# A change to a kernel

A Trainium2 kernel in raw Bass. Each change is traced through the code before it is run; then its result is given, and at the end why.

## The inputs

From the reference program:

~~~python
D_MODEL = 1024
BATCH = 1
SEQ = 512
DEPTH = 1
DEC_BATCH = 8
DEC_SEQ = 8
PAST_LEN = 2048
PAGE_SIZE = 128
A_GROUPS = ((128, 1), (512, 4), (2048, 16))
A_N_GROUPS = 3
A_HEADS = 8
A_HEAD_DIM = 64
A_WIDTH = A_HEADS * A_HEAD_DIM
A_STEPS = 128
A_BLOCK = 128
B_CHUNK = 128
B_GROUPS = 8
B_WIDTH = D_MODEL
B_GROUP_DIM = B_WIDTH // B_GROUPS
MOE_GROUPS = 4
MOE_EXPERTS_PER_GROUP = 4
MOE_EXPERTS = MOE_GROUPS * MOE_EXPERTS_PER_GROUP
MOE_TOP_K = 2
MOE_HIDDEN = 512
EPS = 1e-6
IN_COLS = 3 * A_N_GROUPS * A_WIDTH + 2 * B_WIDTH + 2 * D_MODEL
kernel_name = 'hybrid_dilated_attn_sgu_hmoe_step'
_drawn_inputs = setup_inputs
def setup_inputs(seed: int = 0) -> dict:
    key = jax.random.key(seed)
    ks = iter(jax.random.split(key, 40))
    def nrm(shape, scale):
        return jax.random.normal(next(ks), shape, jnp.float32) * scale
    L, D = DEPTH, D_MODEL
    x_prompt = nrm((BATCH, SEQ, D), 1.0)
    x_sample = nrm((DEC_BATCH, DEC_SEQ, D), 1.0)
    cache_kv_w128 = nrm((L, DEC_BATCH, min(A_GROUPS[0][0], PAST_LEN), 2, A_HEADS, A_HEAD_DIM), 1.0)
    cache_kv_w512 = nrm((L, DEC_BATCH, min(A_GROUPS[1][0], PAST_LEN), 2, A_HEADS, A_HEAD_DIM), 1.0)
    cache_kv_w2048 = nrm((L, DEC_BATCH, min(A_GROUPS[2][0], PAST_LEN), 2, A_HEADS, A_HEAD_DIM), 1.0)
    c_prompt = nrm((BATCH, D), 1.0)
    c_sample = nrm((DEC_BATCH, D), 1.0)
    return {
        'x_prompt': x_prompt,
        'x_sample': x_sample,
        'cache_kv_w128': cache_kv_w128,
        'cache_kv_w512': cache_kv_w512,
        'cache_kv_w2048': cache_kv_w2048,
        'c_prompt': c_prompt,
        'c_sample': c_sample,
        'w_ada': nrm((L, D, 6 * D), 0.5 * D ** -0.5),
        'b_ada': nrm((L, 6 * D), 0.02),
        'norm1_g': 1.0 + nrm((L, D), 0.05),
        'norm2_g': 1.0 + nrm((L, D), 0.05),
        'w_in': nrm((L, D, IN_COLS), D ** -0.5),
        'sgu_ln_g': 1.0 + nrm((L, B_WIDTH), 0.05),
        'sgu_ln_b': nrm((L, B_WIDTH), 0.02),
        'sgu_w': jnp.tril(nrm((L, B_GROUPS, B_CHUNK, B_CHUNK), B_CHUNK ** -0.5)),
        'sgu_b': 1.0 + nrm((L, B_GROUPS, B_CHUNK), 0.1),
        'w_pa': nrm((L, A_WIDTH, D), A_WIDTH ** -0.5),
        'w_pb': nrm((L, B_WIDTH, D), B_WIDTH ** -0.5),
        'w_o': nrm((L, D, D), D ** -0.5),
        'w_route_group': nrm((L, D, MOE_GROUPS), D ** -0.5),
        'b_route_group': nrm((L, MOE_GROUPS), 0.01),
        'w_route_expert': nrm((L, MOE_GROUPS, D, MOE_EXPERTS_PER_GROUP), D ** -0.5),
        'b_route_expert': nrm((L, MOE_GROUPS, MOE_EXPERTS_PER_GROUP), 0.01),
        'w_gate': nrm((L, MOE_EXPERTS, D, MOE_HIDDEN), D ** -0.5),
        'w_up': nrm((L, MOE_EXPERTS, D, MOE_HIDDEN), D ** -0.5),
        'w_down': nrm((L, MOE_EXPERTS, MOE_HIDDEN, D), MOE_HIDDEN ** -0.5),
        'normf_g': 1.0 + nrm((D,), 0.05),
        'w_ada_final': nrm((D, 2 * D), 0.5 * D ** -0.5),
        'b_ada_final': nrm((2 * D,), 0.02),
    }
def setup_inputs(seed=0):
    import zlib
    import numpy as np
    out = dict(_drawn_inputs(seed))
    spreads = {}
    factors = {'cache_kv_w128': 5.943,
     'cache_kv_w512': 2.905,
     'norm2_g': 3.394,
     'sgu_ln_b': 2.753,
     'sgu_b': 4.274,
     'b_route_group': 8.0,
     'b_route_expert': 8.0,
     'cache_kv_w2048': 4.329}
    for name, (base, spread) in spreads.items():
        noise = np.random.default_rng([zlib.crc32(name.encode()), seed]).standard_normal(out[name].shape)
        drawn = base * np.exp(spread * noise) if base else spread * noise
        out[name] = __import__('jax').numpy.asarray(drawn.astype(out[name].dtype))
    for name, factor in factors.items():
        out[name] = (out[name] * factor).astype(out[name].dtype)
    return out
~~~

## The kernel

This version passes the check below. Parts that the changes do not touch are left out, as marked.

~~~python
from contextlib import ExitStack
import numpy as np
import concourse.bass as bass
from concourse import mybir
F32 = mybir.dt.float32
F32R = mybir.dt.float32r
U32 = mybir.dt.uint32
ALU = mybir.AluOpType
ACT = mybir.ActivationFunctionType
AX = mybir.AxisListType
P = 128
D = 1024
KD = D // P
SEQ, NB, NT = 512, 8, 8
NS = NB * NT
TILES = 5
ROWS = [P] * 4 + [NS]
TOK = SEQ + NS
# ... lines 19 to 23 left out
CH = 512
# ... lines 25 to 30 left out
SLOT = 4096
# ... lines 32 to 44 left out
    at = 0
# ... lines 46 to 115 left out
def copy_keys(tp, KT, kTs, wait_keys_read):
    def copy(eng, unit, b, x):
# ... lines 118 to 122 left out
        if tp.users[u] == "act":
            unit.activation(dst[:, :, STEPS:KEYS], new, ACT.Copy)
# ... lines 125 to 128 left out
        if tp.users[u] == "act":
            unit.activation(dst[:, :, 0:STEPS], src, ACT.Copy).then_inc(tp.done(u), 1)
# ... lines 131 to 137 left out
        self.users, self.first = [], {}
    def stage(self, name, uses, user):
        self.first[name] = len(self.users)
# ... lines 141 to 153 left out
def build(nc, t, out):
    ctx = ExitStack()
    with ctx:
# ... lines 157 to 163 left out
        WK0 = MIX0 + TILES * D
        KEPT0 = WK0 + WORK
# ... lines 166 to 182 left out
        def at(start, *shape):
            return shaped(arena[:, start:start + int(np.prod(shape))], shape)
        laid = {}
        def part(start, *shape):
            n = int(np.prod(shape))
            if (start, n) not in laid:
                laid[start, n] = nc.alloc_sbuf_tensor_at(f"part_{start}_{n}", [P, n], F32R, offset=base + 4 * start)
# ... lines 190 to 198 left out
        mix = at(MIX0, TILES, D)
# ... lines 200 to 203 left out
        mod = at(WK0, 3, 2, D)
        gain1 = at(WK0 + 4096, D)
        lng, lnb = at(WK0 + 5120, D), at(WK0 + 6144, D)
        x0 = at(WK0 + 7168, TILES, D)
        obT, obT_lo = parts(WK0, KEPT0, KD, TOK)
        sguw = at(WK0 + 12288, H, P)
        sguT = at(WK0 + 13312, H, P)
        sguTs = at(WK0 + 14336, H, NS)
        crow = at(MIX0, D)
        modrow = at(MIX0 + 1024, CH)
        modbias = at(MIX0 + 2048, CH)
        junk1 = at(MIX0 + 3072, D)
        qn = at(MIX0, TILES, CH)
        kn = at(MIX0 + 2560, TILES, CH)
        vn = at(MIX0 + 5120, 4, CH)
        qT = at(MIX0 + 7168, 4, SEQ)
        kT = at(MIX0 + 9216, 4, SEQ)
        scs = [at(MIX0, H, 2 * P), at(MIX0 + 11264, H, 2 * P)]
        pT = at(MIX0 + 13312, 2, H, P)
        abias = at(MIX0 + 15360, 2, H, P)
        oe = at(MIX0 + 17408, 2, OW)
        cT, row_a = at(KEPT0 + 4608, KD, 32), at(KEPT0 + 4864, CH)
        rowbias = at(MIX0 + 18976, 2, CH)
        KT = at(MIX0, KT_SLOTS, 4, KEYS)
        om = at(MIX0 + 5440, AW)
        pT01, pT2, pTn = at(MIX0 + 5952, 2, P), at(MIX0 + 6208, 2, P), at(MIX0 + 6464, P)
        ssc = at(MIX0 + 6592, 2, 3, KEYS)
        sbias = at(MIX0 + 7408, 3, KEYS)
        vnew = at(MIX0 + 7816, 2, AW)
        Qm = at(MIX0 + 8840, 2 * 2048 + 16)
        oin = at(MIX0 + 12960, 4, 3 * OW)
        pnew = at(MIX0 + 19296, 3 * NT)
        gain = at(WK0 + 6144, D)
        sga = at(WK0 + 7168, TILES, D)
        x1 = sga
        mixT, mixT_lo = hT, hT_lo
        gt_tmp = at(WK0 + 14336, CH)
        hrow = at(MIX0, TILES, D)
        junk = at(KEPT0 + 6 * CH, D)
        h2T = at(HT0, KD, TOK)
        wrt = stat[:, 340:500].rearrange("p (k n) -> p k n", k=KD)
        brt = stat[:, 312:332]
        snm, sden, sf = (stat[:, 512 + 6 * n:518 + 6 * n].rearrange("p (b g) -> p b g", b=2) for n in range(3))
        smin = stat[:, 530:532]
        gp, w1, w2 = (stat[:, 540 + 5 * n:545 + 5 * n] for n in range(3))
        rounds_f = stat[:, 560:561]
        rounds_u = stat[:, 561:562].bitcast(U32)
        tok_u = stat[:, 600:620].bitcast(U32).rearrange("p (k i a) -> p k i a", k=2, i=TILES)
        row_u = stat[:, 570:580].bitcast(U32).rearrange("p (k i) -> p k i", k=2)
        slot_u = stat[:, 580:584].bitcast(U32).rearrange("p (b n) -> p b n", b=2)
        dest_u = stat[:, 584:588].bitcast(U32).rearrange("p (b n) -> p b n", b=2)
        RT0 = KEPT0 + 6 * CH + D
        def rt(start, *shape):
            return at(RT0 + start, *shape)
        lg, eg = rt(0, TILES, 20), rt(100, TILES, 4)
        eq4, cand4, on_g, on_1, on_2 = (rt(120 + 20 * n, TILES, 4) for n in range(5))
        esel, esel2 = rt(220, TILES, 4), rt(240, TILES, 4)
        sc5, id5, e1m, e2m = (rt(260 + 5 * n, TILES) for n in range(4))
        pick, m1, m2, mask, place = (rt(280 + 80 * n, TILES, 16) for n in range(5))
        rowf = rt(680, 2, TILES)
        tmp5 = rt(690, TILES, 4, 4)
        MOE_SLOTS = 6
        TAIL0 = MOE_SLOTS * SLOT
        xg = at(TAIL0, 2, D)
# ... lines 268 to 273 stand in the diff
            return at(first, 4, CH), *parts(first + HALF, first, 4, CH)
        yg = at(4 * SLOT, TILES, 2, D)
        junk_end = at(4 * SLOT + TILES * 2 * D, D)
        sgubT, sgubTs = stat[:, 640:648], stat[:, 648:656]
        ss, rs, lnr = stat[:, 152:157], stat[:, 160:165], stat[:, 168:173]
        bns = stat[:, 176:236].rearrange("p (i n) -> p i n", i=TILES)
        mv = stat[:, 240:250].rearrange("p (i n) -> p i n", i=TILES)
        nmin = stat[:, 176:208].rearrange("p (i h) -> p i h", i=4)
        fw, fd = (stat[:, a:a + 96].rearrange("p (i g h) -> p i g h", i=4, g=3) for a in (312, 408))
        KV_OUTS = [4, 4 + 10, 4 + 10 + 10]
        const_in, x_in, c_in = sem("const_in"), sem("x_in"), sem("c_in")
        slot_in = [sem(f"slot_in{i}") for i in range(SLOTS)]
        mm_filled, mm_act, mm_dve = sem("mm_filled"), sem("mm_act"), sem("mm_dve")
        tp_filled, tp_act, tp_dve = sem("tp_filled"), sem("tp_act"), sem("tp_dve")
        act_step, dve_step, pool_step = sem("act_step"), sem("dve_step"), sem("pool_step")
        silu_done = sem("silu_done")
        hi_done, lo_done = sem("hi_done"), sem("lo_done")
        turned_hi = sem("turned_hi")
        row_out, mod_in = sem("row_out"), sem("mod_in")
        ada_read, ada_out = sem("ada_read"), sem("ada_out")
        rowbias_in = [sem(f"rowbias_in{n}") for n in range(2)]
        q_zero, gain_used = sem("q_zero"), sem("gain_used")
        bias_zero, mix_out, mix_back = sem("bias_zero"), sem("mix_out"), sem("mix_back")
        bias_in, rowbias_zero = sem("bias_in"), sem("rowbias_zero")
        o_out = [sem(f"o_out{i}") for i in range(2)]
        stat_set = sem("stat_set")
        gain_in, sq_done, var_done, sqrt_done, hn_done = (sem(n) for n in (
            "gain_in", "sq_done", "var_done", "sqrt_done", "hn_done"))
        sgu_in, ln_in, lnvar, lnsqrt, vn_done, vout = (sem(n) for n in (
            "sgu_in", "ln_in", "lnvar", "lnsqrt", "vn_done", "vout"))
        sb_in, pn_ready = sem("sb_in"), sem("pn_ready")
        vnew_in = [sem(f"vnew_in{i}") for i in range(2)]
        q_spread, kt_read, s_max, s_exp, p_ready = (sem(n) for n in (
            "q_spread", "kt_read", "s_max", "s_exp", "p_ready"))
# ... lines 308 to 313 stand in the diff
        at_filled, at_hi, at_lo, y0_filled, y1_filled, y0_out, y1_out, e_hi, e_lo = (sem(n) for n in (
            "at_filled", "at_hi", "at_lo", "y0_filled", "y1_filled", "y0_out", "y1_out", "e_hi", "e_lo"))
        sq3, var3, sqrt3, y_done, y_final = (sem(n) for n in ("sq3", "var3", "sqrt3", "y_done", "y_final"))
        yg_in = pair("yg_in")
        x2_done = sem("x2_done")
        pool_turn = sem("pool_turn")
        x1_in, x1_done, h2_done, rt_in, rt_exp_in, rt_exp, mask_done, rows_done, zero_out, tok_out = (
            sem(n) for n in ("x1_in", "x1_done", "h2_done", "rt_in", "rt_exp_in", "rt_exp", "mask_done", "rows_done",
                             "zero_out", "tok_out"))
        hn_scaled, vn_scaled = sem("hn_scaled"), sem("vn_scaled")
        y1_scaled = sem("y1_scaled")
        sq2, var2, sqrt2 = sem("sq2"), sem("var2"), sem("sqrt2")
        h2_out, xg_zero = sem("h2_out"), sem("xg_zero")
        kv_out, abias_in, scored, exped, oin_in, lse_dif, lse_exp, oc_done = (
            sem(n) for n in ("kv_out", "abias_in", "scored", "exped",
                             "oin_in", "lse_dif", "lse_exp", "oc_done"))
        mm = Ring([psum[:, b, :] for b in range(5)], mm_filled, mm_act, mm_dve)
        ada_bank = psum[:, 5, :]
        tp = Ring([psum[:, b, :] for b in (6, 7)], tp_filled, tp_act, tp_dve)
        tp.stage("c", 1, "dve")
        for s in range(2):
            mm.stage(f"shift{s}", 2, "act")
            mm.stage(f"scale{s}", 2, "dve")
        tp.stage("h", 2 * TILES, "dve")
        mm.stage("v", 2 * TILES, "act")
        tp.stage("sgu", 3, "dve")
        tp.stage("rep", 1, "dve")
        mm.stage("u", 2 * TILES, "act")
        mm.stage("sgu", 2 * TILES, "dve")
        tp.stage("ob", 2 * TILES, "dve")
        mm.stage("gb", 2 * TILES, "act")
        mm.stage("pb", 2 * TILES, "dve")
        GT = [(g, i, [i - 1, i] if g == 0 and i else [i]) for g in range(3) for i in range(4)]
        for g in range(3):
            if g == 0:
                mm.stage("q0", TILES, "act")
            mm.stage(f"k{g}", TILES, "dve")
            mm.stage(f"w{g}", TILES, "act")
            tp.stage(f"qk{g}", 2 * TILES, "act")
            for i in range(5):
                if i < 4:
                    mm.stage(f"s{g}{i}", 2 * len(GT[4 * g + i][2]), "dve")
                if i == 4 and g < 2:
                    mm.stage(f"q{g + 1}", TILES, "act")
                if i:
                    tp.stage(f"p{g}{i - 1}", 2 * len(GT[4 * g + i - 1][2]), "act")
                    mm.stage(f"o{g}{i - 1}", 1, "dve")
        PT_AT = 11
        KT_USER = ["act", "dve"] * 6 + ["act"]
# ... lines 363 to 385 left out
        modp, mods = dram("modp", (2, 3 * D)), dram("mods", (2, NS, 3 * D))
        mixd = dram("mixd", (TOK, D))
        h2d = dram("h2d", (TOK, D))
        yd = dram("yd", (2 * TOK + CAP, D))
# ... lines 390 to 406 left out
        def put_chunks(name, last, w, js, between=None):
            for j, pair_ in zip(js, last):
                for m, h in zip(pair_, halves(w, j)):
                    put(name, [m], h)
                    split[-1] = True
                    if between is not None:
# ... lines 413 to 418 left out
        def put_ada(G, count):
            w, _, col = ada[G]
            for _ in range(count):
# ... lines 422 to 468 left out
                eng.sem_inc(s, count)
        block = ctx.enter_context(nc.Block())
        def wait_slot_read(eng, n):
            last = slot_last[n]
            if isinstance(last, tuple):
                eng.wait_ge(ada_read if last[0] == "ada" else tp_filled, last[1] + 1)
            else:
                eng.wait_ge(mm_filled, last + 1)
        def wait_keys_read(eng, n):
            b, x = divmod(n, XT)
            quad = [x < x1_ for _, x1_ in QUADS].index(True)
            if quad == 3:
                eng.wait_ge(mm_filled, mm.first[f"ss{b}"] + 1)
            else:
                eng.wait_ge(kt_read, 3 * b + quad + 1)
        def store_rows(eng, G):
            eng.wait_ge(ada_out, G + 1)
            for j in range(4):
                r, at_ = 4 * (G - 1) + j, 32 * j
                cols = slice((r % 6) * CH, (r % 6 + 1) * CH)
                eng.dma_start(modp[r // 6:r // 6 + 1, cols], row_a[at_:at_ + 1, :]).then_inc(row_out, 16)
                eng.dma_start(mods[r // 6].rearrange("(b t) n -> b t n", t=NT)[:, :, cols],
                              row_a[at_ + 1:at_ + 9, :].unsqueeze(1).to_broadcast([NB, NT, CH])).then_inc(row_out, 16)
        @block.sync
        def _(sp):
            for n, src in enumerate(stream):
                if n >= SLOTS:
                    wait_slot_read(sp, n - SLOTS)
                if split[n]:
                    sp.dma_start(half_slot(n)[0], src).then_inc(slot_in[n % SLOTS], 16)
                else:
                    for part_, a in src if isinstance(src, list) else [(slice(0, src.shape[1]), src)]:
                        dst = slot(n).rearrange("p (k n) -> p k n", n=a.shape[-1])[:, part_, :]
                        sp.dma_start(dst, a).then_inc(slot_in[n % SLOTS], 16)
                for G in range(1, 4):
                    if n == S0[f"ada{G}"][-1] + SLOTS + 1:
                        store_rows(sp, G)
            def load(w, e, at_, h):
                src = w[bass.ds(e, 1)] if at_ < 4 else w[bass.ds(e, 1), :, h * CH:(h + 1) * CH]
                src = src.rearrange("a (k p) n -> p (a k) n", p=P)
                src = src[:, 4 * h:4 * h + 4, :] if at_ < 4 else src
                sp.dma_start(expert_half(at_ + h)[0], src).then_inc(half_in[at_ + h], 16)
            for at_ in range(4):
                last = max(n for n in range(N_SLOTS) if n % SLOTS == at_)
                wait_slot_read(sp, last)
                load(t[("w_gate", "w_up")[at_ // 2]][0], 0, at_ - at_ % 2, at_ % 2)
            sp.wait_ge(mm_filled, mm.first["rt"] + TILES)
            for h in range(2):
                load(t["w_down"][0], 0, 4, h)
            def next_pair(w, at_, read, n, e):
# ... lines 519 to 527 stand in the diff
                    one = (it % PAIRS) * 2 + 1 if par == 0 else ((it + 1) % PAIRS) * 2
                    two = ((it + 1) % PAIRS) * 2 + par
                    next_pair(t["w_up"][0], 2, UP_READ, n + 2, one)
                    next_pair(t["w_gate"][0], 0, GATE_READ, n + 2, two)
                    next_pair(t["w_down"][0], 4, DOWN_READ, n + 2, one)
            next_pair(t["w_up"][0], 2, UP_READ, rounds * E_ALL, E_ALL - 1)
            next_pair(t["w_down"][0], 4, DOWN_READ, rounds * E_ALL, E_ALL - 1)
        @block.gpsimd
        def _(pool):
            pool.dma_start(crow[0:1, :], t["c_prompt"]).then_inc(c_in, 16)
            pool.dma_start(crow[1:1 + NB, :], t["c_sample"]).then_inc(c_in, 16)
            pool.dma_start(cst[:, :], t["consts"]).then_inc(const_in, 16)
            pool.dma_start(x0[:, 0:4, :], t["x_prompt"][0].rearrange("(i p) d -> p i d", p=P)).then_inc(x_in, 16)
            pool.dma_start(x0[0:NS, 4, :], t["x_sample"].rearrange("b t d -> (b t) d")).then_inc(x_in, 16)
            pool.dma_start(gain1, t["norm1_g"].partition_broadcast(P)).then_inc(gain_in, 16)
            def load_biases(dst, G, signal):
                _, b, col = ada[G]
                for j in range(4):
                    c0 = col * ADA_COLS + j * CH
                    pool.dma_start(dst[32 * j:32 * j + 9, :], b[c0:c0 + CH].rearrange("(a n) -> a n", a=1
                                                                                     ).partition_broadcast(9)
                                   ).then_inc(signal, 16)
            def row_biases(G):
                if G == 1:
                    pool.memset(rowbias, 0.0).then_inc(rowbias_zero, 1)
                    pool.wait_ge(rowbias_zero, 1)
                if G == 3:
                    pool.wait_ge(ada_out, 2)
                load_biases(rowbias[:, (G - 1) % 2, :], G, rowbias_in[(G - 1) % 2])
            def load_modulation(norm):
                pool.wait_ge(row_out, 32 * (8, 12)[norm])
                for v, which in enumerate((2, 0, 1)):
                    cols = slice(v * D, (v + 1) * D)
                    pool.dma_start(mod[:, which, 0, :], modp[norm:norm + 1, cols].partition_broadcast(P)).then_inc(mod_in, 16)
                    pool.dma_start(mod[0:NS, which, 1, :], mods[norm, :, cols]).then_inc(mod_in, 16)
            pool.memset(modbias, 0.0).then_inc(bias_zero, 1)
            pool.wait_ge(bias_zero, 1)
            load_biases(modbias, 0, bias_in)
            pool.dma_start(slots_d, t["empty_slots"]).then_inc(zero_out, 16)
            pool.dma_start(tok_u.rearrange("p k i a -> p (k i a)"), t["token_places"]).then_inc(zero_out, 16)
            pool.wait_ge(zero_out, 32)
            pool.dma_start(sguw, t["sgu_w"][0].rearrange("g t s -> t g s")).then_inc(sgu_in, 16)
            pool.dma_start(stat[0:H, 384:512], t["sgu_b"][0]).then_inc(sgu_in, 16)
            pool.dma_start(lng, t["sgu_ln_g"].partition_broadcast(P)).then_inc(ln_in, 16)
            pool.dma_start(lnb, t["sgu_ln_b"].partition_broadcast(P)).then_inc(ln_in, 16)
            def add_shift(i, x, shift, scaled, done):
                n = ROWS[i]
                pool.wait_ge(scaled, i + 1)
                nc.gpsimd.tensor_tensor(x[0:n, :], x[0:n, :], shift[0:n, :], ALU.add).then_inc(done, 1)
            mm.wait_emptied(pool, mm.first["shift1"] + 1)
# ... lines 578 to 639 left out
            for i in range(TILES):
                pool.wait_ge(h2_done, i + 1)
                pool.dma_start(h2d[i * P:i * P + ROWS[i], :], hrow[0:ROWS[i], i, :]).then_inc(h2_out, 16)
            pool.wait_ge(gain_used, 1)
            pool.dma_start(gain, t["normf_g"].rearrange("(a n) -> a n", a=1).partition_broadcast(P)).then_inc(gain_in, 16)
            pool.wait_ge(h2_out, 16 * TILES)
# ... lines 646 to 658 left out
            def fetch(it, par, turned):
# ... lines 660 to 662 left out
                if turned is not None:
# ... lines 664 to 667 left out
            def scatter(row, after, par):
                pool.dma_start(dest_u[:, par, :], slots_d[bass.ds(row, CAP), :]).then_inc(dest_in[par], 16)
                pool.wait_ge(dest_in[par], after * 16)
                pool.wait_ge(y0_out, after * 2 + par)
                pool.wait_ge(y1_out, after * 2 + par)
                pool.wait_ge(y_out[1 - par], after * 16 if par == 0 else after * 16 + 16)
# ... lines 674 to 708 left out
        def _(pe):
# ... lines 710 to 722 left out
            def three_passes(out_, hi, lo, w_hi, w_lo, start, stop):
                nc.tensor.matmul(out_, hi, w_hi, start=start, stop=False)
                nc.tensor.matmul(out_, hi, w_lo, start=False, stop=False)
                last_product[0] = nc.tensor.matmul(out_, lo, w_hi, start=False, stop=stop)
# ... lines 727 to 738 left out
            def project(name, lhs, j, g=0, ada_from=None):
                for half in range(2):
                    for i in range(TILES):
                        half_product(name, lhs, j, g, half, i)
                    if ada_from is not None:
                        ada_step(g + 1, ada_from + half)
            def half_product(name, lhs, j, g, half, i):
                n = S0[name][2 * j + half]
                half_wait(n)
                _, w_hi, w_lo = half_slot(n)
# ... lines 749 to 751 left out
                for k in range(4):
                    hi, lo = ((x[:, 4 * half + k, SEQ:TOK] if i == 4 else perm(x[:, 4 * half + k, :], g, i))
                              for x in lhs)
                    three_passes(mm.bank(m)[0:ROWS[i], :], hi, lo, w_hi[:, k, :], w_lo[:, k, :],
# ... lines 756 to 999 left out
                    ins = nc.tensor.matmul(tp.bank(m)[:, 16 * i:16 * i + 16], c_("before") if own_tile else c_("ones"),
                                           mask[:, e, :], start=(e == 0), stop=last)
# ... lines 1002 to 1017 left out
            def hidden(par, bank, at_, h, split_to, done):
                pe.wait_ge(e_lo, split_to)
                _, w_hi, w_lo = expert_half(at_ + h)
# ... lines 1021 to 1029 left out
            def down(done, split_to):
                pe.wait_ge(at_lo, done)
                for c in range(2):
                    pe.wait_ge(e_lo, split_to + c)
                    pe.wait_ge((y0_out, y1_out)[c], done)
                    _, w_hi, w_lo = expert_half(4 + c)
# ... lines 1036 to 1042 left out
            hidden(0, GATE, 0, 0, 7, gate_read)
            hidden(0, GATE, 0, 1, 8, gate_filled)
            def expert(n, par, after):
                for c in range(2):
                    turn_tokens(1 - par, n + 1, after, c)
                hidden(par, UP, 2, 0, n * 6 + 9, up_read)
                hidden(par, UP, 2, 1, n * 6 + 10, up_filled)
                pe.wait_ge(x_lo, n * 2 + 4)
                pe.wait_ge(sg_done, n + 1)
                hidden(1 - par, GATE, 0, 0, n * 6 + 11, gate_read)
                turn_hidden(n + 1)
                hidden(1 - par, GATE, 0, 1, n * 6 + 12, gate_filled)
                down(n + 1, n * 6 + 13)
            expert(0, 0, 0)
            with pe.Fori(0, rounds * PAIRS - 1) as it:
                expert(it * 2 + 1, 1, it + 1)
                expert(it * 2 + 2, 0, it + 1)
# ... lines 1060 to 1065 left out
        def _(act):
# ... lines 1067 to 1071 left out
            def empty(ring, m, dst, n, func, scale=1.0, cols=CH, src=None):
                ring.wait_filled(act, m)
                nc.scalar.activation(dst, ring.bank(m)[0:n, 0:cols] if src is None else src, func,
                                     scale=scale).then_inc(ring.done(m), 1)
            parted = [0]
            def split_to(last):
                for n in range(parted[0], min(last + 1, N_SLOTS)):
                    if split[n]:
                        raw, hi, _ = half_slot(n)
                        act.wait_ge(slot_in[n % SLOTS], slot_total[n])
                        nc.scalar.activation(hi, raw, ACT.Copy).then_inc(hi_done, 1)
                    parted[0] = n + 1
            def turn_hi(first, u, n, dst):
                tp.wait_filled(act, first + u)
                nc.scalar.activation(dst, tp.bank(first + u)[:, 0:4 * n].rearrange("p (k n) -> p k n", k=4),
                                     ACT.Copy).then_inc(turned_hi, 1)
            def turn_in(first, u, n, dst):
                m = first + u
                empty(tp, m, dst, P, ACT.Copy, src=tp.bank(m)[:, 0:4 * n].rearrange("p (k n) -> p k n", k=4))
# ... lines 1091 to 1103 left out
            for s in range(2):
                w = (P, NS)[s]
                for j in range(2):
                    m = mm.first[f"shift{s}"] + j
                    empty(mm, m, mod[0:w, 0, s, j * CH:(j + 1) * CH], w, ACT.Copy)
# ... lines 1109 to 1138 left out
            def copy_q(g):
                for i in range(TILES):
# ... lines 1141 to 1143 left out
                    empty(mm, mm.first[f"q{g}"] + i, qn[0:n, i, :], n, ACT.Copy, scale=DH ** -0.5)
# ... lines 1145 to 1158 left out
            for g in range(3):
# ... lines 1160 to 1163 left out
                for i in range(TILES):
# ... lines 1165 to 1167 left out
                    ins = nc.scalar.activation(vn[:, i, :] if i < 4 else vs[0:NS, g, :], mm.bank(m)[0:n, :], ACT.Copy)
# ... lines 1169 to 1188 left out
            for b in range(NB + 2):
# ... lines 1190 to 1193 left out
                    for x in range(0, XT, 2):
                        key_copy(act, nc.scalar, b, x)
                if b >= 2:
                    u = tp.first[f"ot{b - 2}"]
                    tp.wait_filled(act, u)
                    nc.scalar.activation(oT[:, :, SEQ + (b - 2) * NT:SEQ + (b - 1) * NT],
                                         tp.bank(u)[:, 0:4 * NT].rearrange("p (j n) -> p j n", j=4),
                                         ACT.Copy).then_inc(tp_act, 1)
                if b < NB:
                    act.wait_ge(s_max, b + 1)
                    for g in range(3):
                        nc.scalar.activation(ssc[:, b % 2, g, :], ssc[:, b % 2, g, :], ACT.Exp,
                                             bias=snm[:, b % 2, g:g + 1],
                                             accum_out=sden[:, b % 2, g:g + 1])
                    nc.scalar.activation(sf[:, b % 2, :], sf[:, b % 2, :], ACT.Exp, scale=-1.0).then_inc(s_exp, 1)
                if b == 0:
                    act.wait_ge(lse_dif, 1)
                    nc.scalar.activation(fw, fw, ACT.Exp, scale=-1.0).then_inc(lse_exp, 1)
                if b == NB:
                    split_to(S0["ga1"][1])
                if b == 1:
                    act.wait_ge(row_out, 32 * 12)
                if 1 <= b <= 4:
                    turn_in(tp.first[f"o{b - 1}"], 0, P, oT[:, :, (b - 1) * P:b * P])
            split_to(S0["pa"][0])
            sigmoid_a(1)
            split_to(S0["wo"][2])
            for i in range(TILES):
                for half in range(2):
                    turn_hi(tp.first["mix"], 2 * i + half, ROWS[i],
                            mixT[:, 4 * half:4 * half + 4, i * P:i * P + ROWS[i]])
            split_to(S0["wo"][3])
            for i in range(TILES + 1):
                if i < TILES:
                    n = ROWS[i]
                    act.wait_ge(x1_done, i + 1)
                    if i:
                        act.wait_ge(sq2, i)
                    nc.scalar.activation(junk[0:n, :], x1[0:n, i, :], ACT.Square,
                                         accum_out=ss[0:n, i:i + 1]).then_inc(sq2, 1)
                if i:
                    act.wait_ge(var2, i)
                    nc.scalar.activation(rs[:, i - 1:i], rs[:, i - 1:i], ACT.Sqrt).then_inc(sqrt2, 1)
            for i in range(TILES):
                for half in range(2):
                    turn_in(tp.first["h2"], 2 * i + half, ROWS[i],
                            h2T[:, 4 * half:4 * half + 4, i * P:i * P + ROWS[i]])
            act.wait_ge(rt_exp_in, 1)
            nc.scalar.activation(eg, eg, ACT.Exp).then_inc(rt_exp, 1)
            act.wait_ge(rt_exp_in, 2)
            nc.scalar.activation(w2, w2, ACT.Exp).then_inc(rt_exp, 1)
            rounds = rounds_of(act)
            def high(at_, loads):
                raw, hi, _ = expert_half(at_)
                act.wait_ge(half_in[at_], loads)
                nc.scalar.activation(hi, raw, ACT.Copy).then_inc(e_hi, 1)
            def tokens_high(par, n, c):
                act.wait_ge(x_filled, n * 2 + c + 1)
                nc.scalar.activation(xgT[:, par, 4 * c:4 * c + 4, :],
                                     psum[:, c, :].rearrange("p (k n) -> p k n", k=4), ACT.Copy).then_inc(x_hi, 1)
            def hidden_high(done):
                act.wait_ge(at_filled, done)
                nc.scalar.activation(acT, psum[:, 4, :].rearrange("p (k n) -> p k n", k=4), ACT.Copy).then_inc(at_hi, 1)
            def silu(n):
                act.wait_ge(gate_filled, n + 1)
                nc.scalar.activation(sg, psum[:, 2, :], ACT.Silu).then_inc(sg_done, 1)
            def result(par, done, after):
                act.wait_ge(y_out[par], after * 16)
                for c, (filled, out_) in enumerate(((y0_filled, y0_out), (y1_filled, y1_out))):
                    act.wait_ge(filled, done + 1)
                    nc.scalar.activation(yb[:, par, c * CH:(c + 1) * CH], psum[:, 5 + c, :], ACT.Copy).then_inc(out_, 1)
            prime(act, 1, y0_out, y1_out)
            prime(act, 6, e_hi)
            for at_ in range(4):
                high(at_, 16)
# ... lines 1269 to 1279 stand in the diff
                high(2, n * 16 + 32)
# ... lines 1281 to 1287 stand in the diff
            last = rounds * E_ALL
            high(4, last * 16)
            high(5, last * 16)
            hidden_high(last)
            result(1, last, rounds * PAIRS)
            for i in range(TILES + 1):
                if i < TILES:
                    n = ROWS[i]
                    act.wait_ge(yg_in[i % 2], 16 * (i // 2 + 1))
                    nc.scalar.activation(yg[0:n, i, 0, :], yg[0:n, i, 0, :], ACT.Copy,
                                         scale=w1[0:n, i:i + 1]).then_inc(y1_scaled, 1)
                if i:
                    n = ROWS[i - 1]
                    act.wait_ge(x2_done, i)
                    if i > 1:
                        act.wait_ge(sq3, i - 1)
                    nc.scalar.activation(junk_end[0:n, :], x1[0:n, i - 1, :], ACT.Square,
                                         accum_out=ss[0:n, i - 1:i]).then_inc(sq3, 1)
                    act.wait_ge(var3, i)
                    nc.scalar.activation(rs[0:n, i - 1:i], rs[0:n, i - 1:i], ACT.Sqrt).then_inc(sqrt3, 1)
        @block.vector
        def _(dve):
            steps = [0]
            def own(ins):
                steps[0] += 1
                ins.then_inc(dve_step, 1)
                dve.wait_ge(dve_step, steps[0])
            V = nc.vector
            parted, turned_by_act = [0], [0]
            def split_to(last):
                for n in range(parted[0], min(last + 1, N_SLOTS)):
                    if split[n]:
                        raw, hi, lo = half_slot(n)
                        dve.wait_ge(hi_done, halves_to[n])
                        V.tensor_tensor(lo, raw, hi, ALU.subtract).then_inc(lo_done, 1)
                    parted[0] = n + 1
            def turn_lo(first, u, n, hi, lo):
                turned_by_act[0] += 1
                dve.wait_ge(turned_hi, turned_by_act[0])
                V.tensor_tensor(lo, tp.bank(first + u)[:, 0:4 * n].rearrange("p (k n) -> p k n", k=4), hi,
                                ALU.subtract).then_inc(tp_dve, 1)
            def turn_tile_lo(name, i, hi, lo):
                for half in range(2):
                    ks, cols = slice(4 * half, 4 * half + 4), slice(i * P, i * P + ROWS[i])
                    turn_lo(tp.first[name], 2 * i + half, ROWS[i], hi[:, ks, cols], lo[:, ks, cols])
            V.memset(stat[:, 152:256], 1.0).then_inc(stat_set, 1)
            dve.wait_ge(stat_set, 1)
            own(V.memset(cT, 0.0))
            m = tp.first["c"]
# ... lines 1337 to 1340 left out
            V.tensor_scalar(rs, ss, 1.0 / D, EPS, ALU.mult, ALU.add).then_inc(var_done, 1)
# ... lines 1342 to 1600 left out
            def variance(i):
                dve.wait_ge(sq2, i + 1)
                V.tensor_scalar(rs[:, i:i + 1], ss[:, i:i + 1], 1.0 / D, EPS, ALU.mult, ALU.add).then_inc(var2, 1)
# ... lines 1604 to 1638 left out
                n = ROWS[i]
                m = mm.first["rt"] + i
                mm.wait_filled(dve, m)
                V.tensor_tensor(lg[0:n, i, :], mm.bank(m)[0:n, 0:20], brt[0:n, :], ALU.add).then_inc(mm_dve, 1)
            mm.wait_emptied(dve, mm.first["rt"] + TILES - 1)
            iota4 = c_("iota")[:, 0:4].unsqueeze(1).to_broadcast([P, TILES, 4])
            def wide(a):
                return a.unsqueeze(2).to_broadcast([P, TILES, 4])
            def first_best(values, best, onehot):
                own(V.tensor_reduce(best, values, AX.X, ALU.max))
                own(V.tensor_tensor(eq4, values, wide(best), ALU.is_equal))
                own(V.scalar_tensor_tensor(out=cand4, in0=eq4, scalar=-99.0, in1=iota4, op0=ALU.mult, op1=ALU.add))
                own(V.tensor_reduce(id5, cand4, AX.X, ALU.min))
                own(V.tensor_scalar(id5, id5, 99.0, None, ALU.add))
                own(V.tensor_tensor(onehot, iota4, wide(id5), ALU.is_equal))
            first_best(lg[:, :, 0:4], sc5, on_g)
            V.tensor_tensor(eg, lg[:, :, 0:4], wide(sc5), ALU.subtract).then_inc(rt_exp_in, 1)
            own(V.tensor_tensor(tmp5, lg[:, :, 4:20].rearrange("p i (g e) -> p i g e", g=4),
                                on_g.unsqueeze(3).to_broadcast([P, TILES, 4, 4]), ALU.mult))
            own(V.tensor_reduce(esel, tmp5.rearrange("p i g e -> p i e g"), AX.X, ALU.add))
            first_best(esel, e1m, on_1)
            own(V.scalar_tensor_tensor(out=esel2, in0=on_1, scalar=NEG, in1=esel, op0=ALU.mult, op1=ALU.add))
            first_best(esel2, e2m, on_2)
            dve.wait_ge(rt_exp, 1)
            own(V.tensor_reduce(gp, eg, AX.X, ALU.add))
            own(V.reciprocal(gp, gp))
            V.tensor_tensor(w2, e2m, e1m, ALU.subtract).then_inc(rt_exp_in, 1)
            for on, mk in ((on_1, m1), (on_2, m2)):
                own(V.tensor_tensor(mk.rearrange("p i (g e) -> p i g e", g=4),
                                    on_g.unsqueeze(3).to_broadcast([P, TILES, 4, 4]),
                                    on.unsqueeze(2).to_broadcast([P, TILES, 4, 4]), ALU.mult))
            own(V.tensor_tensor(mask, m1, m2, ALU.add))
            V.tensor_tensor(mask, mask, c_("valid").unsqueeze(2).to_broadcast([P, TILES, 16]), ALU.mult).then_inc(mask_done, 1)
            dve.wait_ge(rt_exp, 2)
            own(V.tensor_scalar(w1, w2, 1.0, None, ALU.add))
            own(V.reciprocal(w1, w1))
            own(V.tensor_tensor(w1, w1, gp, ALU.mult))
            own(V.tensor_tensor(w2, w2, w1, ALU.mult))
            m = tp.first["pos"]
            tp.wait_filled(dve, m)
            own(V.tensor_tensor(place, tp.bank(m)[:, 0:80].rearrange("p (i e) -> p i e", e=16),
                                c_("ebase").unsqueeze(1).to_broadcast([P, TILES, 16]), ALU.add))
            own(V.tensor_reduce(rounds_f, tp.bank(m)[:, 80:96], AX.X, ALU.max))
            own(V.tensor_scalar(sc5, c_("iota")[:, 0:TILES], float(CAP), rounds_f, ALU.mult, ALU.is_lt))
            own(V.tensor_reduce(rounds_f, sc5, AX.X, ALU.add))
            own(V.tensor_scalar(rounds_f, rounds_f, 1.0, None, ALU.max))
            V.tensor_copy(rounds_u, rounds_f).then_inc(tp_dve, 1)
            for k, mk in enumerate((m1, m2)):
                own(V.tensor_tensor(pick, place, mk, ALU.mult))
# ... lines 1688 to 1695 stand in the diff
                dve.wait_ge(x_hi, n * 2 + c + 1)
                V.tensor_tensor(xgT_lo[:, par, 4 * c:4 * c + 4, :], psum[:, c, :].rearrange("p (k n) -> p k n", k=4),
                                xgT[:, par, 4 * c:4 * c + 4, :], ALU.subtract).then_inc(x_lo, 1)
            def hidden_low(done):
                dve.wait_ge(at_hi, done)
                V.tensor_tensor(acT_lo, psum[:, 4, :].rearrange("p (k n) -> p k n", k=4), acT,
                                ALU.subtract).then_inc(at_lo, 1)
            def gated(done):
                dve.wait_ge(up_filled, done + 1)
                dve.wait_ge(sg_done, done)
                V.tensor_tensor(ac, psum[:, 3, :], sg, ALU.mult).then_inc(ac_done, 1)
            prime(dve, 6, e_lo)
            for at_ in range(4):
# ... lines 1709 to 1726 stand in the diff
            last = rounds * E_ALL
            low(4, last * 6 + 5)
            gated(last)
            low(5, last * 6 + 6)
            hidden_low(last)
            scale_gain(1)
            def add_experts(i):
                n, s = ROWS[i], i // 4
                y1, y2 = yg[0:n, i, 0, :], yg[0:n, i, 1, :]
                x = x1[0:n, i, :]
                dve.wait_ge(y1_scaled, i + 1)
                own(V.scalar_tensor_tensor(out=y1, in0=y2, scalar=w2[0:n, i:i + 1], in1=y1, op0=ALU.mult, op1=ALU.add))
                own(V.tensor_tensor(y1, y1, mod[0:n, 2, s, :], ALU.mult))
                V.tensor_tensor(x, x, y1, ALU.add).then_inc(x2_done, 1)
                dve.wait_ge(x2_done, i + 1)
                own(V.tensor_tensor(y1, x, mod[0:n, 1, s, :], ALU.mult))
            def last_norm(i):
                n, s = ROWS[i], i // 4
                x = x1[0:n, i, :]
                dve.wait_ge(sqrt3, i + 1)
                own(V.reciprocal(rs[0:n, i:i + 1], rs[0:n, i:i + 1]))
                V.scalar_tensor_tensor(out=x, in0=yg[0:n, i, 0, :], scalar=rs[0:n, i:i + 1], in1=mod[0:n, 0, s, :],
                                       op0=ALU.mult, op1=ALU.add).then_inc(y_done, 1)
            for i in range(TILES + 1):
                if i < TILES:
                    add_experts(i)
                if i:
                    last_norm(i - 1)
                if i < TILES:
                    n = ROWS[i]
                    dve.wait_ge(sq3, i + 1)
                    V.tensor_scalar(rs[0:n, i:i + 1], ss[0:n, i:i + 1], 1.0 / D, EPS, ALU.mult, ALU.add).then_inc(var3, 1)
_INS = ["x_prompt", "x_sample", "cache_kv_w128", "cache_kv_w512", "cache_kv_w2048", "c_prompt", "c_sample", "w_ada",
        "b_ada", "norm1_g", "norm2_g", "w_in", "sgu_ln_g", "sgu_ln_b", "sgu_w", "sgu_b", "w_pa", "w_pb", "w_o",
        "w_route_group", "b_route_group", "w_route_expert", "b_route_expert", "w_gate", "w_up", "w_down", "normf_g",
        "w_ada_final", "b_ada_final"]
_OUTS = [(1, SEQ, D), (NB, NT, D)] + [(1, 1, min(w, SEQ), 2, H, DH) for w in WINS] + [(1, NB, NT, 2, H, DH)] * 3 + [
    (1, NB, NT, D)]
def kernel(**inputs):
    import numpy as _np
    import concourse.bacc as _bacc
    from concourse import mybir as _mybir
    from concourse.bass_utils import run_bass_kernel_spmd as _run
    nc = _bacc.Bacc("TRN2", target_bir_lowering=False, num_devices=1)
    arrays, t = {}, {}
    given = {name: _np.ascontiguousarray(inputs[name]) for name in _INS}
    given |= {"consts": constants(), "pbias": prompt_bias(), "sbias": sample_bias(),
              "empty_slots": empty_slots(), "token_places": token_places()}
    for name, a in given.items():
# ... lines 1776 to 1785 left out
~~~

## The check

Each version is built for the chip and then run in the instruction-level simulator with its race detector on. The run must end, and the outputs must be finite and agree with the reference within bounds. A version can fail by a data race, a semaphore race, a deadlock, NaN or inf, wrong values, a read of memory that it has not written, or a refusal by the build. The simulator fills memory that was never written with NaN and refuses most reads of bytes that still belong to an earlier tile.

## Change 1, to the kernel above

~~~diff
--- before.py
+++ after.py
@@ -268,6 +268,7 @@
         yb = at(TAIL0 + 2 * D, 2, D)
         acT, acT_lo = parts(TAIL0 + 4 * D, TAIL0 + 4 * D + CH, 4, P)
         sg, ac = at(TAIL0 + 5 * D, CH), at(TAIL0 + 5 * D + CH, CH)
+        ahead = [at(WK0 + 12288, 4, CH), at(TAIL0 + 2 * D, 4, CH)]
         xgT, xgT_lo = parts(KEPT0, KEPT0 + 2 * D, 2, KD, P)
         def expert_half(n):
             first = n * SLOT
@@ -308,6 +309,7 @@
         def pair(name):
             return [sem(f"{name}{n}") for n in range(2)]
         half_in = [sem(f"half_in{n}") for n in range(MOE_SLOTS)]
+        ahead_in = pair("ahead_in")
         idx_in, xg_in, dest_in, y_out = pair("idx_in"), pair("xg_in"), pair("dest_in"), pair("y_out")
         x_filled, x_hi, x_lo, gate_read, gate_filled, sg_done, up_read, up_filled, ac_done = (sem(n) for n in (
             "x_filled", "x_hi", "x_lo", "gate_read", "gate_filled", "sg_done", "up_read", "up_filled", "ac_done"))
@@ -519,9 +521,12 @@
                 for h in range(2):
                     sp.wait_ge(read[h], n)
                     load(w, e, at_, h)
+            gate1 = t["w_gate"][0][1].rearrange("(k p) n -> p k n", p=P)
+            sp.dma_start(ahead[0], gate1[:, 0:4, :]).then_inc(ahead_in[0], 16)
+            sp.wait_ge(h2_out, 16 * TILES)
+            sp.dma_start(ahead[1], gate1[:, 4:8, :]).then_inc(ahead_in[1], 16)
             GATE_READ, UP_READ, DOWN_READ = (gate_read, gate_filled), (up_read, up_filled), (y0_filled, y1_filled)
             rounds = rounds_of(sp)
-            next_pair(t["w_gate"][0], 0, GATE_READ, 1, 1)
             with sp.Fori(0, rounds * PAIRS - 1) as it:
                 for par in range(2):
                     n = it * 2 + par
@@ -1269,11 +1274,18 @@
             for c in range(2):
                 tokens_high(0, 0, c)
             silu(0)
-            def expert(n, par, after):
+            def ahead_high(h):
+                act.wait_ge(ahead_in[h], 16)
+                act.wait_ge((gate_read, gate_filled)[h], 1)
+                nc.scalar.activation(expert_half(h)[1], ahead[h], ACT.Copy).then_inc(e_hi, 1)
+            def expert(n, par, after, first=False):
                 for c in range(2):
                     tokens_high(1 - par, n + 1, c)
-                high(0, n * 16 + 32)
-                high(1, n * 16 + 32)
+                for h in range(2):
+                    if first:
+                        ahead_high(h)
+                    else:
+                        high(h, n * 16 + 16)
                 high(4, n * 16 + 16)
                 hidden_high(n + 1)
                 high(5, n * 16 + 16)
@@ -1281,7 +1293,7 @@
                 silu(n + 1)
                 high(3, n * 16 + 32)
                 result(par, n + 1, after)
-            expert(0, 0, 1)
+            expert(0, 0, 1, first=True)
             with act.Fori(0, rounds * PAIRS - 1) as it:
                 expert(it * 2 + 1, 1, it + 1)
                 expert(it * 2 + 2, 0, it + 2)
@@ -1688,8 +1700,9 @@
                 own(V.tensor_reduce(rowf[:, k, :], pick, AX.X, ALU.add))
             V.tensor_copy(row_u, rowf).then_inc(rows_done, 1)
             rounds = rounds_of(dve)
-            def low(at_, made):
-                raw, hi, lo = expert_half(at_)
+            def low(at_, made, raw=None):
+                slot_raw, hi, lo = expert_half(at_)
+                raw = slot_raw if raw is None else raw
                 dve.wait_ge(e_hi, made)
                 V.tensor_tensor(lo, raw, hi, ALU.subtract).then_inc(e_lo, 1)
             def tokens_low(par, n, c):
@@ -1709,18 +1722,18 @@
                 low(at_, at_ + 7)
             for c in range(2):
                 tokens_low(0, 0, c)
-            def expert(n, par):
+            def expert(n, par, gate_raw=(None, None)):
                 for c in range(2):
                     tokens_low(1 - par, n + 1, c)
-                low(0, n * 6 + 11)
-                low(1, n * 6 + 12)
+                for h in range(2):
+                    low(h, n * 6 + 11 + h, gate_raw[h])
                 gated(n + 1)
                 low(4, n * 6 + 13)
                 hidden_low(n + 1)
                 low(5, n * 6 + 14)
                 low(2, n * 6 + 15)
                 low(3, n * 6 + 16)
-            expert(0, 0)
+            expert(0, 0, ahead)
             with dve.Fori(0, rounds * PAIRS - 1) as it:
                 expert(it * 2 + 1, 1)
                 expert(it * 2 + 2, 0)
~~~

### Trace

1. Hunks in order.
- Views: `ahead = [at(WK0 + 12288, 4, CH), at(TAIL0 + 2 * D, 4, CH)]`, two 2048-word buffers.
- Semaphores: `ahead_in = pair("ahead_in")`.
- SP: `next_pair(t["w_gate"][0], 0, GATE_READ, 1, 1)` goes. In its place come two DMAs into `ahead`, with `sp.wait_ge(h2_out, 16 * TILES)` between them.
- ACT: `ahead_high` reads `ahead[h]` in the first `expert`; later calls wait `n * 16 + 16` instead of `n * 16 + 32` on `half_in[0]` and `half_in[1]`. `expert(0, 0, 1, first=True)`.
- DVE: `low` takes an optional `raw`; `expert(0, 0, ahead)`.

2. Source and shape. `gate1 = t["w_gate"][0][1].rearrange("(k p) n -> p k n", p=P)` is [128, 8, 512], cut to k 0:4 and 4:8. `load` with `at_` = 0 takes expert e, `"a (k p) n -> p (a k) n"`, then `4 * h:4 * h + 4`. The removed call had e = 1. Same expert, same halves, same [128, 4, 512] target. `ahead` comes from `at`, as the raw slot view does in `return at(first, 4, CH), *parts(...)`, so the dtype of the DMA target and of the ACT and DVE inputs is unchanged. All operands are in SBUF, starting at partition 0.

3. What lies at `ahead[1]`? Words TAIL0+2048 to TAIL0+4096. `yb = at(TAIL0 + 2 * D, 2, D)` is exactly the same words. `xg` ends at TAIL0+2048 and `acT` starts at TAIL0+4096, so those neighbours are clear. The alias with `yb` needs orders on both sides: before the load, and between its reads and the first `yb` write.

4. Before the load of `ahead[1]`. TAIL0 is 24576, so the words are 26624 to 28672. MIX0's value is in left-out lines, but the tail ends at TAIL0+6*D = 30720, which fits WK0 = MIX0 + 5120 and MIX0 = 25600; then `hrow = at(MIX0, TILES, D)` covers them. The readers of the finished `hrow` are the `h2d` stores, each `.then_inc(h2_out, 16)`, and the PE turns into `h2T`. SP has already passed `sp.wait_ge(mm_filled, mm.first["rt"] + TILES)`, the router products that consume `h2T`; the new wait for 80 = 16 * 5 covers all five stores. Since 80 is the full sum, partial DMA completions cannot meet it. The DMA page of the Trainium skill says only the full increment means the data has landed, and this wait asks for the full sum. Pool issues these stores with no need of SP's later work, so the wait cannot form a cycle.

5. Is `yb` written early by something else? The printed uses are `result` on ACT and the scatter on Pool, which waits `y0_out` and `y1_out` at `after * 2 + par`; with the prime of 1, the first scatter needs 2, the first `result`. Pool's lines 646 to 658 are left out and might touch the tail; the printed name `xg_zero` points at `xg` only.

6. The first write of `yb` against the last read of `ahead[1]`. Counts on `e_lo`: prime 6, four initial lows make 10, `low(0)` makes 11, `low(1)` with `ahead[1]` makes 12, `low(4)` makes 13. ACT's `result(0, 1, 1)` waits `y0_filled` at 2 before its write. PE's `down(1, 13)` opens with `pe.wait_ge(e_lo, split_to + c)` = 13, and its products raise `y0_filled`. SP's use of `DOWN_READ` at `n + 2` = 2 for the first down agrees that the count starts at 1. So `yb` is written only after DVE's subtract completed. ACT's own read of `ahead[1]` raised `e_hi` to 12, on which that subtract waited. The alias is ordered.

7. `ahead[0]`: WK0+12288 to WK0+14336. `x1` = `sga` ends at WK0+12288, `gt_tmp` starts at WK0+14336, and `mod` and `gain` lie below. Older tenants are `sguw`, `sguT`, `oe` (MIX0+17408 = WK0+12288), part of `oin`, `rowbias` (to WK0+14880) and `pnew`. They belong to the modulation, SGU and attention phases, all of which feed `x1`, `h2` and the router product. SP issues this DMA after the router wait and the `w_down` loads, so those uses are behind it. Some exact uses of `oe` and `rowbias` are in left-out lines. In the MoE phase the router scratch sits at RT0 above KEPT0, and `xgT` at KEPT0; nothing printed falls in these words.

8. Overwriting slots 0 and 1. `parts(first + HALF, first, 4, CH)` puts hi at `first + HALF` and lo on the raw words. The removed `next_pair` used to wait `read[h]` at 1 before reloading. Who protects PE's reads of expert 0 now? `act.wait_ge((gate_read, gate_filled)[h], 1)` precedes the hi write, and these are raised by the `hidden(0, GATE, 0, h, ...)` calls. DVE's lo write waits `e_hi` at 11 or 12, hence after the ACT instruction that waited. Both writes follow PE's products on that half. DVE reads `ahead[h]` after ACT's wait on `ahead_in[h]`, so the landing is ordered for it too through `e_hi`.

9. The next reload. Loop it = 0, par = 0: `next_pair(t["w_gate"][0], 0, GATE_READ, 2, 2)` waits `gate_read` at 2, raised by PE's expert 1 gate product, which waited `e_lo` at 11. So DVE's lo write into slot 0 precedes the DMA; likewise half 1 through 12 and `gate_filled`.

10. `half_in[0]` counts. Start: 16 (expert 0). The load for expert 2 makes 32; ACT n = 1 waits 1 * 16 + 16 = 32. Middle, n = 7: experts 2 to 8 add seven loads, 128; the wait is 128. Last with one round: SP's n runs 0 to 13, 14 loads, 15 in all, 240; ACT n = 14 waits 240. Two loads never fly together on one half, as each waits for the previous expert's read. Up and down loads are unchanged, so `high(2, n * 16 + 32)` and `high(4, n * 16 + 16)` keep their counts.

11. Deadlock check at the first `expert`. ACT waits `ahead_in`, which SP issues before `rounds_of(sp)` and the loop, and then `gate_read` and `gate_filled`, already needed by `silu(0)`. Nothing SP waits for there depends on those ACT instructions. `e_hi` and `e_lo` still rise once per call in the same order, so PE's constants 11, 12, 13 hold.

12. Build. `pair` is defined before `ahead_in`; the Python default `gate_raw=(None, None)` makes later calls use the slot. Two more semaphores; the total is not printed, but the lists shown are below the 256 on the core, of which some are reserved.

13. Weighing. The riskiest access is the load of `ahead[1]` over `hrow` and under `yb`: closed by `sp.wait_ge(h2_out, 16 * TILES)` on one side and `pe.wait_ge(e_lo, split_to + c)` on the other. What remains open is only the left-out lines and the layout constants. The forecast is a pass.

Verdict before the run: it passes the check (chance of passing: 85 in 100).

### Result

The version passed the check. It also gave the right result on a Trainium2 chip.

## Why change 1 passed

A near version failed with a semaphore race:

~~~text
SemaphoreRace: Activation (I-7727) waits for semaphore $156 half_in0 >= 16, which can be met by SP (I-322) (incremented it to 16) and also by SP (I-336) (incremented it to 32): on hardware the wait may pass after either.
~~~

From that version to this one:

~~~diff
--- before.py
+++ after.py
@@ -310,4 +310,5 @@
             return [sem(f"{name}{n}") for n in range(2)]
         half_in = [sem(f"half_in{n}") for n in range(MOE_SLOTS)]
+        ahead_in = pair("ahead_in")
         idx_in, xg_in, dest_in, y_out = pair("idx_in"), pair("xg_in"), pair("dest_in"), pair("y_out")
         x_filled, x_hi, x_lo, gate_read, gate_filled, sg_done, up_read, up_filled, ac_done = (sem(n) for n in (
@@ -522,7 +523,7 @@
                     load(w, e, at_, h)
             gate1 = t["w_gate"][0][1].rearrange("(k p) n -> p k n", p=P)
-            sp.dma_start(ahead[0], gate1[:, 0:4, :]).then_inc(half_in[0], 16)
+            sp.dma_start(ahead[0], gate1[:, 0:4, :]).then_inc(ahead_in[0], 16)
             sp.wait_ge(h2_out, 16 * TILES)
-            sp.dma_start(ahead[1], gate1[:, 4:8, :]).then_inc(half_in[1], 16)
+            sp.dma_start(ahead[1], gate1[:, 4:8, :]).then_inc(ahead_in[1], 16)
             GATE_READ, UP_READ, DOWN_READ = (gate_read, gate_filled), (up_read, up_filled), (y0_filled, y1_filled)
             rounds = rounds_of(sp)
@@ -1248,7 +1249,6 @@
             nc.scalar.activation(w2, w2, ACT.Exp).then_inc(rt_exp, 1)
             rounds = rounds_of(act)
-            def high(at_, loads, raw=None):
-                slot_raw, hi, _ = expert_half(at_)
-                raw = slot_raw if raw is None else raw
+            def high(at_, loads):
+                raw, hi, _ = expert_half(at_)
                 act.wait_ge(half_in[at_], loads)
                 nc.scalar.activation(hi, raw, ACT.Copy).then_inc(e_hi, 1)
@@ -1275,11 +1275,16 @@
                 tokens_high(0, 0, c)
             silu(0)
-            def expert(n, par, after, gate_raw=(None, None)):
+            def ahead_high(h):
+                act.wait_ge(ahead_in[h], 16)
+                act.wait_ge((gate_read, gate_filled)[h], 1)
+                nc.scalar.activation(expert_half(h)[1], ahead[h], ACT.Copy).then_inc(e_hi, 1)
+            def expert(n, par, after, first=False):
                 for c in range(2):
                     tokens_high(1 - par, n + 1, c)
                 for h in range(2):
-                    if gate_raw[h] is not None:
-                        act.wait_ge((gate_read, gate_filled)[h], 1)
-                    high(h, n * 16 + 32, gate_raw[h])
+                    if first:
+                        ahead_high(h)
+                    else:
+                        high(h, n * 16 + 16)
                 high(4, n * 16 + 16)
                 hidden_high(n + 1)
@@ -1289,5 +1294,5 @@
                 high(3, n * 16 + 32)
                 result(par, n + 1, after)
-            expert(0, 0, 1, ahead)
+            expert(0, 0, 1, first=True)
             with act.Fori(0, rounds * PAIRS - 1) as it:
                 expert(it * 2 + 1, 1, it + 1)
~~~

The easiest place to break was the completion count of the early gate load. The removed `next_pair(t["w_gate"][0], 0, GATE_READ, 1, 1)` issued expert 1's load only after `gate_read` and `gate_filled` reached 1, hence after ACT's initial `high(at_, 16)` on the same half: PE's first gate products wait on `e_lo`, DVE's lows on `e_hi`, ACT's copies on `half_in`.

The new DMA into `ahead[0]` has no such wait. The near version let it increment `half_in[0]`. The message shows ACT's wait for 16 met by SP I-322 (16) or SP I-336 (32): in SP's order the first two increments of `half_in[0]` are expert 0's load and the `ahead[0]` load. The rule comes from the message; the DMA page of the Trainium skill adds that two DMAs in flight on one semaphore can fill each other's count.

Here `ahead_in = pair("ahead_in")` gives each early load its own semaphore with one increment and one wait, `act.wait_ge(ahead_in[h], 16)`. The next increment of `half_in[0]` is the loop's load, which waits `gate_read` at 2. The later count drops to `n * 16 + 16` accordingly.

The reuse of `yb`'s words holds because `result` waits for `y0_filled`, which follows PE's wait for `e_lo` at 13.

The trace in hindsight. The forecast was right. Step 10 decided it, with step 9: the count of 32 at n = 1, 128 at n = 7 and 240 at n = 14 recounts correctly, and "Two loads never fly together on one half" is the fact that the near version broke. The trace did not ask what sharing `half_in` would have done, nor say that each `ahead_in` gets a single increment.

Step 6 is false in a detail: `down(1, 13)` "opens with" the `e_lo` wait; it opens with `pe.wait_ge(at_lo, done)`. Its 13 is right for the first half, and the order it claims stands.

Step 4's MIX0 = 25600 is a guess. Steps 5 and 7 rest partly on left-out lines. The pass shows no race there in the simulated run.

To carry over. When a load is moved ahead of the wait that used to order it, check whether an earlier wait on its completion semaphore may still be pending; if so, and if the load is not ordered after the increments that this wait counts either, a second increment on that semaphore can meet it; if the load gets its own semaphore instead, the later counts must be recounted.
